# Transformer block: bidirectional gated delta rule, latent attention and squared-ReLU MLP

A Trainium2 kernel in Tile, and a series of changes to it. Each change is traced through the code, then its result is given.

The kernel keeps activations transposed, with features on partitions and 1024 tokens along the free dimension, and splits most fp32 matmul operands into a high and a low `F32R` part so that three products give one accurate matmul. `Mem` hands out tiles of tags `"u"` (32 slots) and `"f"` (5 slots), while weights stream through `wraw` (3 slots) and `ws` (4 slots) and results that must wait are parked in DRAM tensors such as `d_z` and `d_u`. The feed-forward layers, apart from the last rows of the second, use a seven-product block scheme: each `Visit` loads two raw weight tiles, forms block sums, and accumulates products in three PSUM banks, and `done` combines them as they arrive in `USUAL` or `EARLY` order. TensorE multiplies, ScalarE copies and applies functions, VectorE and GpSimd subtract and add, and the DMAs move data. Tile derives the waits between engines from the order in which the code writes the accesses to each tile.

## The inputs

The reference program's inputs, by name, type and shape:

~~~text
x: float32 [1, 1024, 1024]
positions: int32 [1, 1024]
norm1_w: float32 [1, 1024]
w_in: float32 [1, 1024, 4528]
q_norm_w: float32 [1, 256]
w_uq: float32 [1, 256, 768]
kv_norm_w: float32 [1, 128]
w_ukv: float32 [1, 128, 1024]
conv_w: float32 [1, 5, 1536]
a_log_f: float32 [1, 4]
dt_bias_f: float32 [1, 4]
a_log_b: float32 [1, 4]
dt_bias_b: float32 [1, 4]
gdn_norm_w: float32 [1, 128]
w_proj_a: float32 [1, 512, 1024]
w_proj_b: float32 [1, 512, 1024]
w_out: float32 [1, 1024, 1024]
norm2_w: float32 [1, 1024]
w_ff1: float32 [1, 1024, 4096]
w_ff2: float32 [1, 4096, 1024]
final_norm_w: float32 [1024]
~~~

## The kernel

This version passes the check below. Parts that the changes do not touch are left out, as marked.

~~~python
import math
from contextlib import ExitStack
import numpy as np
import concourse.bass as bass
import concourse.tile as tile
from concourse import mybir
from concourse._compat import with_exitstack
from concourse.masks import make_identity
F32 = mybir.dt.float32
F32R = mybir.dt.float32r
I32 = mybir.dt.int32
AF = mybir.ActivationFunctionType
ALU = mybir.AluOpType
AX = mybir.AxisListType
PSUM = bass.MemoryType.PSUM
DRAM = bass.MemoryType.DRAM
D = 1024
S = 1024
DFF = 4096
NH = 8
H = 4
C = 128
N = S // C
EPS = 1e-6
SCALE = 1.0 / math.sqrt(96.0)
GMIN = -120.0
MAGIC = 12582912.0
HALF = 512
ORDER = "kkkmrvGGklGtvSvvGsciiSigiigcSSgiQigQQiiQgQgQigQgiQqgigoggiKVKVViKgigogigzzqggzqKqzggV"
PIECES = tuple((i, i + 256) for i in range(0, S, 256))
K0 = 6
LEAD, LAG = 3, 2
VS, VS2 = (3, 4), (0, 1)
HQ = 0
NP = (4, 4, 4, 4, 3, 3, 2, 0)
NUNIT = 32
NFILL = 5
class Mem:
    def __init__(self, pool, tag, n):
        self.pool, self.tag, self.n = pool, tag, n
        self.live, self.k, self.peak = 0, 0, 0
    def alloc(self, r=False):
        self.live += 1
        self.k += 1
        self.peak = max(self.peak, self.live)
        assert self.live <= self.n, "no room"
        t = self.pool.tile([128, 1024], F32R if r else F32, tag=self.tag,
                           name=f"{self.tag}{self.k}", bufs=self.n)
        return Buf(self, t, r)
    def pair(self):
        return self.alloc(True), self.alloc(True)
class Buf:
    def __init__(self, mem, t, r):
        self.mem = mem
        self.r = t if r else None
        self.ap = t.bitcast(F32) if r else t
    def free(self):
        self.mem.live -= 1
def bc(ap, n):
    return ap.unsqueeze(2).to_broadcast([ap.shape[0], ap.shape[1], n])
def bcm(ap, n):
    return ap.unsqueeze(1).to_broadcast([ap.shape[0], n, ap.shape[1]])
@with_exitstack
def block_kernel(ctx: ExitStack, tc: tile.TileContext, xT, pos, cpar, gpar, w_in, w_uq, w_ukv,
                 w_proj, w_out, w_ff1, w_ff2, w_ff2t, out):
    nc = tc.nc
    V, G, A, T = nc.vector, nc.gpsimd, nc.scalar, nc.tensor
    cp = ctx.enter_context(tc.tile_pool(name="cp", bufs=1))
    wp = ctx.enter_context(tc.tile_pool(name="wp", bufs=1))
    psA = ctx.enter_context(tc.tile_pool(name="psA", bufs=2, space=PSUM))
    psB = ctx.enter_context(tc.tile_pool(name="psB", bufs=4, space=PSUM))
    dr = ctx.enter_context(tc.tile_pool(name="dr", bufs=1, space=DRAM))
    up = ctx.enter_context(tc.tile_pool(name="up", bufs=1))
    mem, fill = Mem(up, "u", NUNIT), Mem(up, "f", NFILL)
    bp = ctx.enter_context(tc.tile_pool(name="bp", bufs=1))
    sp = ctx.enter_context(tc.tile_pool(name="sp", bufs=1))
    def big(name):
        return bp.tile([128, 4096], F32, tag="b", name=name)
    def pa(name):
        return psA.tile([128, 1024], F32, tag="A", name=name)
    def pb(name):
        return psB.tile([128, 512], F32, tag="B", name=name)
    ident = cp.tile([128, 128], F32, name="ident")
    make_identity(nc, ident)
    ones = cp.tile([128, 128], F32, name="ones")
    V.memset(ones, 1.0)
    par = cp.tile([128, cpar.shape[1]], F32, name="par")
    nc.sync.dma_start(par, cpar)
    gp = cp.tile([64, 2], F32, name="gp")
    nc.sync.dma_start(gp, gpar)
    N1, N2, NF, QN, KVN, GN, CW, FREQ, PHI = 0, 8, 16, 24, 26, 27, 28, 88, 89
    def pcol(i):
        return par[:, i:i + 1]
    eps_t = cp.tile([128, 4], F32, name="eps_t")
# ... lines 95 to 97 left out
    def wtile(src, name):
        raw = wp.tile([128, 1024], F32, tag="wraw", name=f"{name}_r", bufs=3)
        nc.sync.dma_start(raw, src)
        hi = wp.tile([128, 1024], F32R, tag="ws", name=f"{name}_h", bufs=4)
        A.copy(hi, raw)
        lo = wp.tile([128, 1024], F32R, tag="ws", name=f"{name}_l", bufs=4)
        V.tensor_tensor(lo, raw, hi.bitcast(F32), ALU.subtract)
        return hi, lo
    HS = [slice(0, HALF), slice(HALF, 2 * HALF)]
    def mm_pass(ps, w, x, start, stop):
        for sl in HS:
            T.matmul(ps[:, sl], w, x[:, sl], start=start, stop=stop)
    def mm3(ps, w, k0, xs):
        n = len(xs)
        for k, x in enumerate(xs):
            wk = w[0][:, (k0 + k) * 128:(k0 + k + 1) * 128]
            mm_pass(ps, wk, x[0].r, k == 0, False)
            mm_pass(ps, wk, x[1].r, False, False)
        for k, x in enumerate(xs):
            mm_pass(ps, w[1][:, (k0 + k) * 128:(k0 + k + 1) * 128], x[0].r, False, k == n - 1)
    def split(h, l, src, eng=V):
        A.copy(h.r, src)
        eng.tensor_tensor(l.r, src, h.ap, ALU.subtract)
    nosync = mybir.DependencyInfo(mybir.DependencyClass.NoSync, mybir.DependencyReason.DATA)
    def ln_exp_table(after):
        pre = A.preload_act_table_set("natural_log_exp_and_others")
        tc.add_manual_dep(pre.ins, after.ins.name, nosync, reason="table")
        def before(ins):
            tc.add_manual_dep(ins.ins, pre.ins.name, nosync, reason="table")
        return before
    def rsqrt(dst, ps, scale, eps, m, t, after=None):
        before = ln_exp_table(after) if after is not None else lambda ins: None
        before(A.activation(dst, ps, AF.Ln, bias=eps, scale=scale))
        A.activation(dst, dst, AF.Exp, scale=-0.5)
        A.activation(t, dst, AF.Square)
        A.activation(m, ps, AF.Identity, bias=eps, scale=scale)
        V.scalar_tensor_tensor(t, t, -0.5, m, ALU.mult, ALU.mult)
        V.scalar_tensor_tensor(dst, t, 1.5, dst, ALU.add, ALU.mult)
    cnt = [0]
    def half(name):
        cnt[0] += 1
        return sp.tile([128, 512], F32, tag="s", name=f"{name}{cnt[0]}", bufs=4)
    def rsqrt_bc(dst, ps, scale, eps, after=None):
        for i, sl in enumerate(HS):
            rsqrt(dst.ap[:, sl], ps[:, sl], scale, eps, half("m"), half("t"),
                  None if i else after)
    w0, xt = [], []
    nw = par[:, N1:N1 + 8]
    for k in range(8):
        if k < 2:
            raw = wp.tile([128, 1024], F32, tag="wraw", name=f"wi{k}_r", bufs=3)
# ... lines 149 to 192 left out
    def z_tile(i):
        if i < 2:
            return zb[i]
        w = wtile(w_in[i], f"wi{i}")
        ps = pa(f"ps_z{i}")
        mm3(ps, w, 0, xs)
        return ps
    def conv_tile(dst, i, ch, slow=False):
        z = z_tile(i)
        if slow:
# ... lines 203 to 216 left out
    kn = cp.tile([128, 32], F32, name="kn")
    d_ks = dr.tile([H, 128, 1024], F32, name="d_ks")
    d_vs = dr.tile([H, 128, 1024], F32, name="d_vs")
    kn_last, vl, vT, qT, Gv, OFv, ZF, ZB, tabs, wts = [], [], {}, {}, {}, {}, [], [], [], {}
    late = [None]
    def stack(src, h, dram):
        t = fill.alloc()
        for q in range(2):
            pst = pb(f"ps_st{h}_{q}")
            for n in range(4):
                o = (q * 4 + n) * C
                T.transpose(pst[:, n * C:(n + 1) * C], src.ap[:, o:o + C], ident)
            A.copy(t.ap[:, HS[q]], pst)
        A.dma_start(dram[h], t.ap)
        return t
    def s_k(h):
        conv_tile(kT[h].ap, h, 4 + h)
        t = stack(kT[h], h, d_ks)
        for n in range(N):
            ins = A.activation(t.ap[:, n * C:(n + 1) * C], t.ap[:, n * C:(n + 1) * C], AF.Square,
                               accum_out=kn[:, h * N + n:h * N + n + 1])
        t.free()
        kn_last[:] = [ins]
        if h == 1:
            r1.free()
            for t in xt:
                t.free()
    zm, d_misc = [], dr.tile([16, 1024], F32, name="d_misc")
    def s_m(_):
        ps = z_tile(4)
        zm.append(mem.alloc())
        A.copy(zm[0].ap, ps)
        G.dma_start(d_misc, zm[0].ap[0:16, :])
    (i_gc, i_be, i_r, i_kd, i_cw, i_br, i_a, i_b, i_c, i_s0, i_s1, i_s2) = range(12)
    sm = cp.tile([64, 4], F32, name="sm")
    rk = cp.tile([128, 64], F32, name="rk")
    rt = cp.tile([128, 64], F32, name="rt")
    st = cp.tile([128, 6, 64], F32, name="st")
    dg = cp.tile([64, 64], F32, name="dg")
    egl = cp.tile([128, 64], F32, name="egl")
    d_vl = dr.tile([4, 64, 128], F32, name="d_vl")
    sv = cp.tile([128, 3, 64], F32, name="sv")
    lo32, hi32, rev = slice(0, 32), slice(32, 64), slice(None, None, -1)
    def L(i, p=slice(0, 64), c=slice(None)):
        t = vl[i // 8]
        return t.ap.rearrange("p (q c) -> p q c", q=8)[p, i % 8, c]
# ... lines 263 to 321 left out
    d_rt = dr.tile([2, 128, 1024], F32, name="d_rt")
# ... lines 323 to 355 left out
    d_g = dr.tile([H, N, 2, 64, 64], F32, name="d_g")
    SYs = []
    def s_G(h):
        t = mem.alloc()
        for q in range(2):
            psg = pb(f"ps_g{h}_{q}")
            for n in range(4):
                kc = kT[h].ap[:, (q * 4 + n) * C:(q * 4 + n + 1) * C]
                T.matmul(psg[:, n * C:(n + 1) * C], kc, kc, start=True, stop=True)
            A.copy(t.ap[:, HS[q]], psg)
        Gv[h] = t.ap.rearrange("p (n c) -> p n c", n=N)
        for f in range(2):
            G.dma_start(d_g[h, :, f].rearrange("n a b -> a n b"),
                        Gv[h][f * 64:(f + 1) * 64, :, f * 64:(f + 1) * 64])
    def s_s(_):
        SY = big("SY")
# ... lines 372 to 389 left out
    d_kr = dr.tile([64, 1024], F32, name="d_kr")
    def s_t(_):
        krs = mem.alloc()
        G.tensor_tensor(zm[0].ap[q64], zm[0].ap[q64], ang[0].ap[q64], ALU.mult)
        A.copy(krs.ap[64:96, :], zm[0].ap[96:128, :])
        A.copy(krs.ap[96:128, :], zm[0].ap[64:96, :])
        G.tensor_tensor(krs.ap[q64], krs.ap[q64], zm[0].ap[q64], ALU.add)
        A.dma_start(d_kr, krs.ap[q64])
        for t in (ang[0], krs, zm[0]):
            t.free()
    def s_v(h):
        vT[h] = mem.alloc()
        conv_tile(vT[h].ap, 5 + h, 8 + h, slow=True)
    def s_S(h):
        stack(vT[h], h, d_vs).free()
        vT[h].free()
    d_x = dr.tile([128, 64, 64], F32, name="d_x")
# ... lines 407 to 421 left out
    d_z = dr.tile([20, 128, 1024], F32, name="d_z")
    def s_g(i):
        ps = z_tile(16 + i)
        t = fill.alloc()
        late[0] = A.activation(t.ap, ps, AF.Silu if i < 4 else AF.Sigmoid)
        A.dma_start(d_z[i], t.ap)
        t.free()
    d_q = dr.tile([NH, 128, 1024], F32, name="d_q")
    d_k = dr.tile([NH // 2, 128, 1024], F32, name="d_k")
    d_v = dr.tile([8, 128, 512], F32, name="d_v")
# ... lines 432 to 456 left out
    def s_c(i):
        if i == 0:
            lat[0] = lora_norm(9, 2, 256, QN, "ps_cq")
        else:
            lat[1] = lora_norm(11, 1, 128, KVN, "ps_ck")[0]
# ... lines 462 to 477 left out
    def s_K(h):
        if h == 0:
            wts["k"] = wtile(w_ukv, "wkv")
        psk = pa(f"ps_kk{h}")
        mm3(psk, wts["k"], h, [lat[1]])
        t = fill.alloc()
        A.copy(t.ap, psk)
        A.dma_start(d_k[h], t.ap)
        t.free()
    def s_V(i):
        for kb in (2 * i, 2 * i + 1):
            ks = slice(kb * 128, (kb + 1) * 128)
            psv = pb(f"ps_vv{kb}")
            for j, (a, b) in enumerate(((0, 0), (0, 1), (1, 0))):
                T.matmul(psv, lat[1][a].r[:, ks], wts["k"][b][:, 512:1024], start=j == 0, stop=j == 2)
            t = half("v")
            A.copy(t, psv)
            A.dma_start(d_v[kb], t)
        if i == 3:
            for t in lat[1]:
                t.free()
# ... lines 499 to 567 left out
    def s_q(h):
        qT[h] = mem.alloc()
        late[0] = conv_tile(qT[h].ap, 12 + h, h, slow=True)
# ... lines 571 to 581 left out
    KST, VST = [mem.alloc() for _ in range(H)], [mem.alloc() for _ in range(H)]
# ... lines 583 to 585 left out
    def nh(lst, n, h):
        return lst[h].ap[:, n * C:(n + 1) * C]
    KQ = []
# ... lines 589 to 601 left out
    OT = [mem.alloc().ap for _ in range(H)]
# ... lines 603 to 628 left out
    def st_k(c):
        step, d, n, cs, cols = c["key"]
        c["t1"] = mem.alloc()
        c["R"], c["vn"] = c["t1"].ap[:, 0:512], c["t1"].ap[:, 512:1024]
        if step:
            pk = pb(f"ps_k{d}_{n}")
            for h in range(H):
                T.matmul(pk[:, hsl[h]], kT[h].ap[:, cs], state[d][:, hsl[h]], start=True, stop=True)
            for h in range(H):
                V.scalar_tensor_tensor(c["R"][:, hsl[h]], pk[:, hsl[h]],
                                       st[:, i_cw, cols[h]:cols[h] + 1], nh(VST, n, h),
                                       ALU.mult, ALU.add)
# ... lines 641 to 672 left out
    def st_o(c):
# ... lines 674 to 680 left out
        for h in range(H):
            if step < N // 2:
                A.copy(OT[h][:, cs], po[:, hsl[h]])
            else:
                V.tensor_tensor(OT[h][:, cs], OT[h][:, cs], po[:, hsl[h]], ALU.add)
# ... lines 686 to 688 left out
    def load_head(h):
        odd = h % 2
        q, k = fill.alloc(), fill.alloc()
        nc.sync.dma_start(q.ap, d_q[h])
        nn, rp = slice(odd * 64, odd * 64 + 64), slice(64 - odd * 64, 128 - odd * 64)
        nc.sync.dma_start(k.ap[nn], d_k[h // 2, nn])
        nc.sync.dma_start(k.ap[rp], d_kr)
        qk[h] = mem.pair(), mem.pair()
        for x, (a, b) in zip((q, k), qk[h]):
            for sl in HS:
                yield
                A.copy(a.r[:, sl], x.ap[:, sl])
                G.tensor_tensor(b.r[:, sl], x.ap[:, sl], a.ap[:, sl], ALU.subtract)
            x.free()
    Ps, PTs = {}, {}
    def attn_scores(h, qb):
# ... lines 705 to 707 left out
        for i, (a, b) in enumerate(((qh, kh), (qh, kl), (ql, kh))):
            for sl in HS:
                T.matmul(pss[:, sl], a.r[:, qsl], b.r[:, sl], start=i == 0, stop=i == 2)
        with tc.high_priority(30):
            sx = sp.tile([128, 2], F32, tag="sx", name=f"sx{h}_{qb}", bufs=6)
            V.tensor_reduce(sx[:, 0:1], pss, AX.X, ALU.max, negate=True)
            P = mem.alloc()
            A.activation(P.ap, pss, AF.Exp, bias=sx[:, 0:1], accum_out=sx[:, 1:2])
# ... lines 716 to 718 left out
        if qb == N - 1:
            for p in qk.pop(h):
                for t in p:
                    t.free()
    def attn_transpose(h, qb):
        qp, qq = divmod(qb, 2)
        if qq == 0:
            PTs[h, qp] = [mem.pair() for _ in range(2)]
        P = Ps.pop((h, qb))
        for kg in range(2):
            pt = pb(f"ps_pt{h}_{qb}_{kg}")
            for k in range(4):
                ko = (kg * 4 + k) * 128
                T.transpose(pt[:, k * 128:(k + 1) * 128], P.ap[:, ko:ko + 128], ident)
            p3 = pt.rearrange("p (k c) -> p k c", k=4)
            hh, ll = PTs[h, qp][kg]
            hv, hf_, lv = (x.rearrange("p (k c) -> p k c", k=4)[:, :, qq * 128:(qq + 1) * 128]
                           for x in (hh.r, hh.ap, ll.r))
            A.copy(hv, p3)
            V.tensor_tensor(lv, p3, hf_, ALU.subtract)
        P.free()
    def attn_out(h, qp):
        nope, rope = slice(0, 64), slice(64, 128)
        if h % 2:
            nope, rope = rope, nope
        PT = PTs.pop((h, qp))
        pso = pb(f"ps_pv{h}_{qp}")
        for kg in range(2):
            for k in range(4):
                kb = kg * 4 + k
                for i in range(2):
                    T.matmul(pso[:, 0:256], VC[kb].r[:, h * 128:(h + 1) * 128],
                             PT[kg][i].r[:, k * 256:(k + 1) * 256],
                             start=kb == 0 and i == 0, stop=kb == 7 and i == 1)
            for t in PT[kg]:
                t.free()
        tmp = sp.tile([128, 256], F32, tag="so", name=f"so{h}_{qp}", bufs=2)
        A.copy(tmp[nope], pso[rope, 0:256])
        V.tensor_tensor(OA[h // 2][nope, qp * 256:(qp + 1) * 256], pso[nope, 0:256],
                        tmp[nope], ALU.add)
    d_s = dr.tile([H, 128, 1024], F32, name="d_s")
    def spill_q():
        for h in range(H):
            A.activation(qT[h].ap, qT[h].ap, AF.Square, scale=128.0 * math.sqrt(EPS))
            nc.sync.dma_start(d_s[h], qT[h].ap)
            qT[h].free()
    VC = []
    spare = (("ws", 4), ("ws", 4), ("wraw", 3))
    def load_v(i):
        raw = wp.tile([128, 1024], F32, tag="wraw", name=f"vr{i}", bufs=3)
        nc.sync.dma_start(raw.rearrange("p (b c) -> p b c", b=2),
                          d_v[2 * i:2 * i + 2].rearrange("b p c -> p b c"))
        for kb in (2 * i, 2 * i + 1):
            if kb < 3:
                t = wp.tile([128, 1024], F32R, tag=spare[kb][0], name=f"vc{kb}", bufs=spare[kb][1])
                t = Buf(mem, t, True)
            else:
                t = mem.alloc(True)
            VC.append(t)
            p4 = raw[:, (kb % 2) * 512:(kb % 2 + 1) * 512].rearrange("p (e t v) -> p e t v", t=2, v=64)
            v5, f5 = (x.rearrange("p (e t c) -> p e t c", t=2, c=128) for x in (t.r, t.ap))
            for t, eng in ((0, G), (1, V)):
                hs, ls = slice(t * 64, t * 64 + 64), slice(64 - t * 64, 128 - t * 64)
                A.copy(v5[:, :, t, hs], p4[:, :, t, :])
                eng.tensor_tensor(v5[:, :, t, ls], p4[:, :, t, :], f5[:, :, t, hs], ALU.subtract)
    before = ln_exp_table(last)
    for d in range(2):
        scan_prep(0, d)
    for step in range(N):
# ... lines 788 to 795 left out
        for i, f in enumerate((st_k, st_v, st_s, st_o)):
            for c in cc:
                f(c)
            if i == 1 and step + 1 < N:
                for d in range(2):
                    scan_prep(step + 1, d)
            if i == 3 and step in VS:
                load_v(VS.index(step))
            if i == 3 and step + 2 == N:
                for t in KQ[1:3]:
                    t.free()
                for _ in load_head(0):
                    pass
            if i == 1 and step + 1 == N:
                for qb in range(LEAD):
                    attn_scores(0, qb)
# ... lines 812 to 815 left out
    def delta_norm(h):
        o = OT[h]
        t1, r = fill.alloc(), fill.alloc()
        nc.sync.dma_start(t1.ap, d_s[h])
        A.activation(r.ap, o, AF.Square)
        V.tensor_tensor(t1.ap, t1.ap, r.ap, ALU.add)
        yield
        ps = [pb(f"ps_on{h}{i}") for i in range(2)]
        for i, sl in enumerate(HS):
            T.matmul(ps[i], ones, t1.ap[:, sl], start=True, stop=True)
        yield
        for i, sl in enumerate(HS):
# ... lines 828 to 839 left out
    OA = [OAb[:, i * 1024:(i + 1) * 1024] for i in range(4)]
# ... lines 841 to 843 left out
    def split_oa():
        for i in range(2):
            oab.append(mem.pair())
            for sl in HS:
                split_part(i, sl, G)
                yield
    def split_part(i, sl, eng=V):
        a, b = oab[i]
        A.copy(a.r[:, sl], OA[i][:, sl])
        eng.tensor_tensor(b.r[:, sl], OA[i][:, sl], a.ap[:, sl], ALU.subtract)
    for i in range(len(items) + LAG):
        if i + LEAD < len(items):
            h, qb = items[i + LEAD]
            attn_scores(h, qb)
            if qb == HQ and h:
                heads.append(load_head(h + 1) if h + 1 < NH else split_oa())
            if (h, qb) == (NH - 1, 6):
                wp0 = wtile(w_proj[0], "wp0")
        if i in VS2:
            load_v(2 + VS2.index(i))
        if i < len(items):
            attn_transpose(*items[i])
        if i >= LAG and items[i - LAG][1] % 2:
            h, qb = items[i - LAG]
            attn_out(h, qb // 2)
            if h == NH - 1:
                if qb == 5:
                    for src in OA[2:]:
                        oab.append(mem.pair())
                    split_part(2, slice(0, 1024))
                    split_part(3, slice(0, 768))
                elif qb == 7:
                    split_part(3, slice(768, 1024))
        if heads and next(heads[0], heads) is heads:
            heads.pop(0)
    assert not heads
    for t in VC[3:]:
# ... lines 881 to 883 left out
    for i in range(2):
        for m in range(8):
            if m % 2 == 0:
                w = wtile(w_proj[i * 4 + m // 2], f"wp{i}_{m}") if i + m else wp0
            sg = fill.alloc()
            nc.sync.dma_start(sg.ap, d_z[4 + i * 8 + m])
            ps = pa(f"ps_p{m}_{i}")
            mm3(ps, w, m % 2 * 4, oab[i * 4:i * 4 + 4])
            if i == 0:
                part.append(mem.alloc())
                with tc.high_priority(200):
                    V.tensor_tensor(part[m].ap, ps, sg.ap, ALU.mult)
                for p in norms[:NP[m]]:
                    next(p, None)
                del norms[:NP[m]]
            else:
                with tc.high_priority(200):
                    V.tensor_tensor(sg.ap, ps, sg.ap, ALU.mult)
                V.tensor_tensor(sg.ap, sg.ap, part[m].ap, ALU.add)
                part[m].free()
                mg.append(mem.pair())
                split(*mg[m], sg.ap)
            sg.free()
        for a, b in oab[i * 4:i * 4 + 4]:
            a.free()
            b.free()
    YB = big("YB")
    Y = [YB[:, i * 1024:(i + 1) * 1024] for i in range(4)] + [fill.alloc().ap for _ in range(4)]
    LT, RT = HS
    XT = [[None] * 8 for _ in range(4)]
    xsq = fill.alloc()
    def operand(src, scale=None):
        t = mem.alloc(True)
        if scale is None:
            A.copy(t.r[:, LT], src)
            V.tensor_tensor(t.r[:, RT], src, t.ap[:, LT], ALU.subtract)
        else:
            A.activation(t.r[:, LT], src, AF.Copy, scale=scale)
            V.scalar_tensor_tensor(t.r[:, RT], src, scale, t.ap[:, LT], ALU.mult, ALU.subtract)
        return t
    t1s = {}
    def x_even(j):
        y, n = Y[2 * j], pcol(N2 + 2 * j)
        XT[j][1] = operand(y[:, LT], n)
        t1s[j] = half("t1")
        V.tensor_tensor(t1s[j], y[:, RT], y[:, LT], ALU.subtract)
        A.activation(t1s[j], t1s[j], AF.Copy, scale=n)
        XT[j][5] = operand(t1s[j])
    def x_odd(j):
        y0, y1, n0, n1 = Y[2 * j], Y[2 * j + 1], pcol(N2 + 2 * j), pcol(N2 + 2 * j + 1)
        XT[j][2] = operand(y1[:, LT], n1)
        XT[j][3] = operand(y1[:, RT], n1)
        t2, t3 = t1s.pop(j), half("t3")
        V.scalar_tensor_tensor(t2, y1[:, RT], n1, t2, ALU.mult, ALU.subtract)
        XT[j][6] = operand(t2)
        A.activation(t3, y0[:, RT], AF.Copy, scale=n0)
        V.scalar_tensor_tensor(t3, y1[:, RT], n1, t3, ALU.mult, ALU.subtract)
        XT[j][7] = operand(t3)
        V.scalar_tensor_tensor(t2, y1[:, LT], n1, t2, ALU.mult, ALU.subtract)
        XT[j][4] = operand(t2)
    for m in range(8):
        w = wtile(w_out[m], f"wo{m}")
        nc.sync.dma_start(Y[m], xT[m * 128:(m + 1) * 128, :])
        ps = pa(f"ps_w{m}")
        mm3(ps, w, 0, mg)
        V.tensor_tensor(Y[m], ps, Y[m], ALU.add)
        for hf in range(2):
# ... lines 951 to 953 left out
            else:
                sq = half("q")
                A.activation(sq, Y[m][:, sl], AF.Square)
                V.tensor_tensor(xsq.ap[:, sl], xsq.ap[:, sl], sq, ALU.add)
# ... lines 958 to 967 left out
    def norm2():
        for sl in HS:
            ps = pb("ps_n2")
            T.matmul(ps, ones, xsq.ap[:, sl], start=True, stop=True)
            rsqrt(r2.ap[:, sl], ps, 1.0 / D, eps_t[:, 0:1], half("m"), half("t"))
    BANK = {1: 0, 6: 0, 7: 0, 4: 0, 5: 1, 3: 1, 2: 2}
    FIRST, FINAL = (1, 5, 2), (4, 3, 2)
    USUAL, EARLY = (1, 2, 6, 5, 7, 3, 4), (1, 5, 2, 3, 6, 7, 4)
    class Visit:
        def __init__(self, name, order, raw, xops, done):
            self.name, self.order, self.raw, self.xops, self.done = name, order, raw, xops, done
            self.g = len(xops)
            self.n = self.g * 128
            self.r = self.sums = self.banks = None
            self.w = {}
        def load(self):
            self.r = []
            for i in range(2):
                t = wp.tile([128, 2, self.n], F32, tag="wraw", name=f"{self.name}_r{i}", bufs=3)
                nc.sync.dma_start(t, self.raw[i])
                self.r.append(t)
        def blocks(self):
            (a11, a21), (a12, a22) = [(t[:, 0], t[:, 1]) for t in self.r]
            s3, s2, s1, s4 = (half(f"s{i}")[:, 0:self.n] for i in (3, 2, 1, 4))
            G.tensor_tensor(s3, a11, a21, ALU.subtract)
            G.tensor_tensor(s2, a22, s3, ALU.subtract)
            G.tensor_tensor(s1, a21, a22, ALU.add)
            G.tensor_tensor(s4, a12, s2, ALU.subtract)
            self.sums = {1: a11, 2: a12, 3: s4, 4: a22, 5: s1, 6: s2, 7: s3}
        def prep(self, i):
            if self.sums is None:
                self.blocks()
            t = wp.tile([128, 2, self.n], F32R, tag="ws", name=f"{self.name}_w{i}", bufs=4)
            src = self.sums[i]
            A.copy(t[:, 0], src)
            V.tensor_tensor(t[:, 1], src, t[:, 0].bitcast(F32), ALU.subtract)
            self.w[i] = t
        def product(self, i):
            if self.banks is None:
                p = pa(f"ps_a{self.name}")
                self.banks = [p[:, LT], p[:, RT], pb(f"ps_d{self.name}")]
            w, ps = self.w.pop(i), self.banks[BANK[i]]
            n = 0
            for a, b in ((0, 0), (0, 1), (1, 0)):
                for k in range(self.g):
                    T.matmul(ps, w[:, a, k * 128:(k + 1) * 128], self.xops[k][i].r[:, HS[b]],
                             start=n == 0 and i in FIRST, stop=n == 3 * self.g - 1,
                             skip_group_check=True)
                    n += 1
            self.done(i, ps)
    def run(visits, each):
        seq = [(v, i) for v in visits for i in v.order]
        ahead = 3
        for n in range(-ahead, len(seq)):
            if n + ahead < len(seq):
                v, i = seq[n + ahead]
                q = visits.index(v)
                if v.r is None:
                    v.load()
                if i == v.order[3] and q + 1 < len(visits):
                    visits[q + 1].load()
                v.prep(i)
            if n >= 0:
                v, i = seq[n]
                each(v, i)
                v.product(i)
    NP1 = 16
    d_u = dr.tile([NP1, 2, 128, 1024], F32, name="d_u")
    def ff1_done(j):
        sa, sb, ua, ub = (mem.alloc() for _ in range(4))
        s = {1: sa.ap[:, LT], 6: sa.ap[:, RT], 7: sb.ap[:, LT], 5: sb.ap[:, RT]}
        u = {2: ua.ap[:, LT], 3: ua.ap[:, RT], 4: ub.ap[:, LT], 5: ub.ap[:, RT]}
        seen, bank = set(), []
        def act(t, src, half_):
            V.scalar_tensor_tensor(t, src, 0.0, r2.ap[:, half_], ALU.max, ALU.mult)
            A.activation(t, t, AF.Square)
        def done(i, ps):
            seen.add(i)
            if i in s:
                A.copy(s[i], ps)
            if i == 2:
                V.tensor_tensor(u[2], s[1], ps, ALU.add)
                act(u[2], u[2], LT)
            if i == 3:
                bank.append(ps)
            if i in (3, 6) and {3, 6} <= seen:
                V.tensor_tensor(u[3], s[6], bank[0], ALU.add)
                act(u[3], u[3], RT)
            if i == 4:
                act(u[4], ps, LT)
            if i in (5, 7) and {5, 7} <= seen:
                V.tensor_tensor(u[5], s[7], s[5], ALU.add)
                act(u[5], u[5], RT)
            if {2, 3, 6} <= seen and i in (2, 3, 6):
                A.dma_start(d_u[j, 0], ua.ap)
            if len(seen) == 7:
                A.dma_start(d_u[j, 1], ub.ap)
                for t in (sa, sb, ua, ub):
                    t.free()
        return done
    state1 = [False]
    def each1(v, i):
        if v.name == "f0" and i == v.order[1] and not state1[0]:
            state1[0] = True
            norm2()
    class Lazy:
        def __init__(self, make):
            self.make, self.f = make, None
        def __call__(self, i, ps):
            if self.f is None:
                self.f = self.make()
            self.f(i, ps)
    run([Visit(f"f{j}", USUAL if j else EARLY, [w_ff1[j, q].rearrange("p (a c) -> p a c", a=2) for q in range(2)],
               XT, Lazy(lambda j=j: ff1_done(j))) for j in range(NP1)], each1)
    for xt_ in XT:
        for t in xt_[1:]:
# ... lines 1084 to 1086 left out
    UT = {}
    def u_prep(j):
        r0, r1, ta, tb = (mem.alloc() for _ in range(4))
        nc.sync.dma_start(r0.ap, d_u[j, 0])
        nc.sync.dma_start(r1.ap, d_u[j, 1])
        b11, b12, b21, b22 = r0.ap[:, LT], r0.ap[:, RT], r1.ap[:, LT], r1.ap[:, RT]
        t1, t2, t3, t4 = ta.ap[:, LT], ta.ap[:, RT], tb.ap[:, LT], tb.ap[:, RT]
        UT[j] = [None] * 8
        G.tensor_tensor(t1, b12, b11, ALU.subtract)
        G.tensor_tensor(t2, b22, t1, ALU.subtract)
        G.tensor_tensor(t3, b22, b12, ALU.subtract)
        G.tensor_tensor(t4, b21, t2, ALU.subtract)
        for i, src in ((1, b11), (2, b21), (6, t2), (5, t1), (7, t3), (3, b22), (4, t4)):
            UT[j][i] = operand(src)
            yield
        for t in (r0, r1, ta, tb):
            t.free()
    PLAN = [(0, 0, 0, 0), (0, 1, 0, 0), (1, 2, 0, 1), (1, 3, 0, 1), (2, 0, 1, 2)]
# ... lines 1105 to 1109 left out
    for m in range(4):
        if m in (0, 1) and left[m] < NP2 - 2:
            PLAN.append((NP2 - 3, m, left[m], NP2 - 3))
            left[m] = NP2 - 2
    for m in range(4):
        PLAN.append((NP2 - 1, m, left[m], NP2 - 1))
    def ff2_done(m):
        y0, y1 = Y[2 * m], Y[2 * m + 1]
        to = {1: (y0, LT), 2: (y0, LT), 6: (y0, RT), 5: (y1, RT), 7: (y1, RT), 3: (y0, RT),
              4: (y1, LT)}
        def done(i, ps):
            y, sl = to[i]
            V.tensor_tensor(y[:, sl], ps, y[:, sl], ALU.add)
        return done
    uses = {}
    for q, (_, m, j0, j1) in enumerate(PLAN):
# ... lines 1126 to 1128 left out
    def need(j):
        while nextj[0] <= j or preps:
            if not preps:
                preps.append(u_prep(nextj[0]))
                nextj[0] += 1
            if next(preps[0], preps) is preps:
                preps.pop()
    class Pairs:
        def __init__(self, j0, j1):
            self.j = range(j0, j1 + 1)
        def __len__(self):
            return len(self.j)
        def __getitem__(self, k):
            return UT[self.j[k]]
    LIVE = 4
    cur = [None]
    freed = set()
    def each2(v, i):
        q = v.q
        if i == v.order[0]:
            if q:
                for j in [j for j, last in uses.items() if last < q and j not in freed]:
                    freed.add(j)
                    for t in UT[j][1:]:
                        t.free()
            need(PLAN[q][0])
        if not preps and nextj[0] < NP2 and nextj[0] - len(freed) < LIVE:
            preps.append(u_prep(nextj[0]))
            nextj[0] += 1
        for _ in range(2):
            if preps and next(preps[0], preps) is preps:
                preps.pop()
    vs = []
    for q, (_, m, j0, j1) in enumerate(PLAN):
        src = w_ff2[m].rearrange("p (a c) -> p a c", a=4)[:, :, j0 * 128:(j1 + 1) * 128]
        v = Visit(f"y{q}", USUAL, [src[:, 0:2], src[:, 2:4]], Pairs(j0, j1), ff2_done(m))
        v.q = q
        vs.append(v)
    run(vs, each2)
    for j in UT:
        if j not in freed:
            for t in UT[j][1:]:
                t.free()
    ul = []
    for f in range(4):
        raw = mem.alloc()
        nc.sync.dma_start(raw.ap, d_u[NP2 + f // 2, f % 2])
        a, b = mem.pair()
        split(a, b, raw.ap)
        raw.free()
        ul.append((a, b))
    w2 = []
    for mp in range(4):
        raw = wp.tile([128, 1024], F32, tag="wraw", name=f"w2_{mp}r", bufs=3)
        nc.sync.dma_start(raw, w_ff2t[mp])
        a, b = mem.pair()
        split(a, b, raw)
        w2.append((a.r, b.r))
    xsq, r3 = mem.alloc(), mem.alloc()
    def finish(sl, n):
        ps = pb(f"ps_n3{n}")
        T.matmul(ps[:, 0:n], ones, xsq.ap[:, sl], start=True, stop=True)
        rsqrt(r3.ap[:, sl], ps[:, 0:n], 1.0 / D, eps_t[:, 0:1], half("m")[:, 0:n], half("t")[:, 0:n])
        for m in range(8):
            if m % 2 == 0:
                yield
            V.scalar_tensor_tensor(Y[m][:, sl], Y[m][:, sl], pcol(NF + m), r3.ap[:, sl],
                                   ALU.mult, ALU.mult)
            nc.sync.dma_start(out[m * 128:(m + 1) * 128, sl], Y[m][:, sl])
    rest = iter(())
    for t0, t1 in PIECES:
        sl, n = slice(t0, t1), t1 - t0
        for m in range(8):
            wh, wl = w2[m // 2]
            ps = pb(f"ps_y{m}_{t0}")
            for j, (w, i) in enumerate(((wh, 0), (wh, 1), (wl, 0))):
                for k in range(4):
                    o = ((m % 2) * 4 + k) * 128
                    x = ul[k][i].r
                    T.matmul(ps[:, 0:n], w[:, o:o + 128], x[:, sl], start=j + k == 0,
                             stop=j == 2 and k == 3)
            V.tensor_tensor(Y[m][:, sl], ps[:, 0:n], Y[m][:, sl], ALU.add)
            if m == 0:
                A.activation(xsq.ap[:, sl], Y[m][:, sl], AF.Square)
            else:
                sq = half("q")
                A.activation(sq[:, 0:n], Y[m][:, sl], AF.Square)
                (G if m < 6 else V).tensor_tensor(xsq.ap[:, sl], xsq.ap[:, sl], sq[:, 0:n], ALU.add)
# ... lines 1217 to 1221 left out
def _blocks(w, kt=8):
    k, m = w.shape
    return np.ascontiguousarray(w.reshape(k // 128, 128, m // 128, 128).transpose(2, 1, 0, 3)
                                .reshape(m // 128, 128, k))
def _layout(i):
    f = np.float32
    a = {}
    a["xT"] = np.ascontiguousarray(np.asarray(i["x"])[0].T)
    a["pos"] = np.ascontiguousarray(np.asarray(i["positions"])[0])
    j = np.arange(0, 32, 2, dtype=f)
    inv = (f(1.0) / np.power(f(10000.0), j / f(32.0))).astype(f)
    cpar = np.zeros((128, 92), f)
    cpar[:, 0:8] = np.asarray(i["norm1_w"])[0].reshape(8, 128).T
    cpar[:, 8:16] = np.asarray(i["norm2_w"])[0].reshape(8, 128).T
    cpar[:, 16:24] = np.asarray(i["final_norm_w"]).reshape(8, 128).T
    cpar[:, 24:26] = np.asarray(i["q_norm_w"])[0].reshape(2, 128).T
    cpar[:, 26] = np.asarray(i["kv_norm_w"])[0]
    cpar[:, 27] = np.asarray(i["gdn_norm_w"])[0]
    cpar[:, 28:88] = np.asarray(i["conv_w"])[0].T.reshape(12, 128, 5).transpose(1, 0, 2).reshape(128, 60)
    cpar[64:128, 88] = np.tile(inv, 4)
    cpar[64:96, 89] = math.pi / 2
    cpar[96:112, 89] = math.pi
    a["cpar"] = cpar
    gpar = np.empty((64, 2), f)
    for c, (n0, n1) in enumerate((("dt_bias_f", "dt_bias_b"), ("a_log_f", "a_log_b"))):
        gpar[:, c] = np.repeat(np.concatenate([np.asarray(i[n0])[0], np.asarray(i[n1])[0]]), N)
    a["gpar"] = gpar
    w = np.asarray(i["w_in"])[0]
    misc = np.zeros((D, 128), f)
    misc[:, 0:16] = w[:, 1952:1968]
    misc[:, 64:96] = w[:, 384:416]
    misc[:, 96:112] = w[:, 400:416]
    misc[:, 112:128] = w[:, 384:400]
    a["w_in"] = _blocks(np.concatenate(
        [w[:, 928:1440], misc, w[:, 1440:1952], w[:, 0:384], w[:, 416:928], w[:, 1968:4528]], 1))
    uq = np.asarray(i["w_uq"])[0]
    cols = []
    for h in range(NH):
        o = uq[:, h * 96:(h + 1) * 96]
        nope, r1, r2 = o[:, 0:64], o[:, 64:80], o[:, 80:96]
        cols += [r1, r2, r2, r1, nope] if h % 2 else [nope, r1, r2, r2, r1]
    a["w_uq"] = np.ascontiguousarray(_blocks(np.concatenate(cols, 1)).reshape(2, 4, 128, 256)
                                     .transpose(0, 2, 1, 3).reshape(2, 128, 1024))
    ukv = np.asarray(i["w_ukv"])[0].reshape(128, NH, 2, 64)
    a["w_ukv"] = np.ascontiguousarray(ukv.transpose(0, 2, 1, 3).reshape(128, 1024))
    wp = [_blocks(np.asarray(i[n])[0]).reshape(4, 2, 128, 512) for n in ("w_proj_a", "w_proj_b")]
    a["w_proj"] = np.concatenate(wp).transpose(0, 2, 1, 3).reshape(8, 128, 1024)
    a["w_out"] = _blocks(np.asarray(i["w_out"])[0])
    f1 = np.asarray(i["w_ff1"])[0].reshape(4, 2, 128, 16, 2, 128)
    a["w_ff1"] = f1.transpose(3, 1, 2, 4, 0, 5).reshape(16, 2, 128, 1024)
    f2 = np.asarray(i["w_ff2"])[0]
    a["w_ff2"] = f2.reshape(16, 2, 128, 4, 2, 128).transpose(3, 2, 1, 4, 0, 5).reshape(4, 128, 8192)
    f2 = f2[3584:].reshape(4, 128, 4, 2, 128)
    a["w_ff2t"] = f2.transpose(2, 1, 3, 0, 4).reshape(4, 128, 1024)
    return {k: np.ascontiguousarray(v) for k, v in a.items()}
_ORDER = ["xT", "pos", "cpar", "gpar", "w_in", "w_uq", "w_ukv", "w_proj", "w_out", "w_ff1", "w_ff2", "w_ff2t"]
def kernel(**inputs):
    import concourse.bacc as bacc
    from concourse.bass_utils import run_bass_kernel_spmd
    arrays = _layout(inputs)
    nc = bacc.Bacc("TRN2", target_bir_lowering=False, num_devices=1)
    args = [nc.dram_tensor(n, arrays[n].shape, mybir.dt.from_np(arrays[n].dtype),
                           kind="ExternalInput").ap() for n in _ORDER]
    out = nc.dram_tensor("outT", (D, S), F32, kind="ExternalOutput").ap()
    with tile.TileContext(nc) as tc:
        block_kernel(tc, *args, out)
    r = run_bass_kernel_spmd(nc, [arrays], core_ids=[0])
    return np.ascontiguousarray(r.results[0]["outT"].T)[None]
~~~

## The check

Each version is built for the chip and then run in the instruction-level simulator with its race detector on. The run must end, and the outputs must be finite and agree with the reference within bounds. A version can fail by a data race (a PSUM bank conflict among them), a semaphore race, a deadlock, NaN or inf, wrong values, a read of memory that it has not written, or a refusal by the build. The simulator fills memory that was never written with NaN and refuses most reads of bytes that still belong to an earlier tile. Tile gives a tile its slot at its first write; tiles of one tag take their slots in the order in which the code first writes them, while other ready work may be reordered; a deadlock over slots is found when the kernel is built.

## Change 1, to the kernel above

~~~diff
--- before.py
+++ after.py
@@ -1015,17 +1015,20 @@
                              skip_group_check=True)
                     n += 1
             self.done(i, ps)
-    def run(visits, each):
+    def run(visits, each=lambda: None):
         seq = [(v, i) for v in visits for i in v.order]
         ahead = 3
         for n in range(-ahead, len(seq)):
             if n + ahead < len(seq):
                 v, i = seq[n + ahead]
-                q = visits.index(v)
-                if v.r is None:
-                    v.load()
-                if i == v.order[3] and q + 1 < len(visits):
-                    visits[q + 1].load()
+                if i == v.order[0]:
+                    q = visits.index(v)
+                    if v.r is None:
+                        v.load()
+                    if q + 1 < len(visits):
+                        nxt = visits[q + 1]
+                if i == v.order[3] and visits.index(v) + 1 < len(visits):
+                    visits[visits.index(v) + 1].load()
                 v.prep(i)
             if n >= 0:
                 v, i = seq[n]
@@ -1049,9 +1052,7 @@
                 V.tensor_tensor(u[2], s[1], ps, ALU.add)
                 act(u[2], u[2], LT)
             if i == 3:
-                bank.append(ps)
-            if i in (3, 6) and {3, 6} <= seen:
-                V.tensor_tensor(u[3], s[6], bank[0], ALU.add)
+                V.tensor_tensor(u[3], s[6], ps, ALU.add)
                 act(u[3], u[3], RT)
             if i == 4:
                 act(u[4], ps, LT)
~~~

The change gathers part of the loading logic in `run` under the first block of each visit, gives `each` a default, and computes `u[3]` when product 3 arrives, from `s[6]` and `ps`. Two things are to be checked: whether every visit's `wraw` tiles are loaded before its first `prep`, and whether `s[6]` is written before `u[3]` reads it under both `USUAL` and `EARLY`.

`run` prepares blocks three ahead of their products. At a visit's first block it tests `if v.r is None:` and loads, and at `v.order[3]` it loads the next visit. So `visits[0]` loads at its own first block, and each later visit has its two `wraw` tiles four blocks before its first `prep`. `nxt` is never read, and both calls of `run` pass `each`. The loads hold.

`s[6]` is `sa.ap[:, RT]`, and its only writer is `A.copy(s[i], ps)` when `done` receives product 6. `USUAL` is `(1, 2, 6, 5, 7, 3, 4)`, where 6 comes before 3.

Visit `f0` uses `EARLY`, `(1, 5, 2, 3, 6, 7, 4)`. Product 1 writes the left half of `sa`. Product 3 comes fourth, and `V.tensor_tensor(u[3], s[6], ps, ALU.add)` reads the right half; product 6 comes fifth. In the sequence of `done` calls the read comes before the write, so nothing makes it wait for that write. `sa` sits in a reused slot of tag `"u"`, and its right half still belongs to an earlier tile, so the read is refused.

Verdict: it reads memory that it has not written, or goes out of bounds.

Result: the version read memory that it had not written, or went out of bounds.

~~~text
RuntimeError: Attempt to read data for sbuf tensor u397_8369 (id: 914) accessed memory that's potentially conflicting with
  - u361_7595 (line 47, id: 808)
~~~

## Change 2, to the kernel above

This one passes the check and is taken as given; a later change starts from it.

~~~diff
--- before.py
+++ after.py
@@ -1015,17 +1015,20 @@
                              skip_group_check=True)
                     n += 1
             self.done(i, ps)
-    def run(visits, each):
+    def run(visits, each=lambda: None):
         seq = [(v, i) for v in visits for i in v.order]
         ahead = 3
         for n in range(-ahead, len(seq)):
             if n + ahead < len(seq):
                 v, i = seq[n + ahead]
-                q = visits.index(v)
-                if v.r is None:
-                    v.load()
-                if i == v.order[3] and q + 1 < len(visits):
-                    visits[q + 1].load()
+                if i == v.order[0]:
+                    q = visits.index(v)
+                    if v.r is None:
+                        v.load()
+                    if q + 1 < len(visits):
+                        nxt = visits[q + 1]
+                if i == v.order[3] and visits.index(v) + 1 < len(visits):
+                    visits[visits.index(v) + 1].load()
                 v.prep(i)
             if n >= 0:
                 v, i = seq[n]
~~~

## Change 3, to the kernel above

~~~diff
--- before.py
+++ after.py
@@ -752,7 +752,7 @@
                              start=kb == 0 and i == 0, stop=kb == 7 and i == 1)
             for t in PT[kg]:
                 t.free()
-        tmp = sp.tile([128, 256], F32, tag="so", name=f"so{h}_{qp}", bufs=2)
+        tmp = half("so")[:, 0:256]
         A.copy(tmp[nope], pso[rope, 0:256])
         V.tensor_tensor(OA[h // 2][nope, qp * 256:(qp + 1) * 256], pso[nope, 0:256],
                         tmp[nope], ALU.add)
@@ -907,13 +907,59 @@
         for a, b in oab[i * 4:i * 4 + 4]:
             a.free()
             b.free()
+    LT, RT = HS
+    BANK = {1: 0, 6: 0, 7: 0, 4: 0, 5: 1, 3: 1, 2: 2}
+    FIRST, FINAL = (1, 5, 2), (4, 3, 2)
+    USUAL, EARLY = (1, 2, 6, 5, 7, 3, 4), (1, 5, 2, 3, 6, 7, 4)
+    class Visit:
+        def __init__(self, name, order, raw, xops, done):
+            self.name, self.order, self.raw, self.xops, self.done = name, order, raw, xops, done
+            self.g = len(xops)
+            self.n = self.g * 128
+            self.r = self.sums = self.banks = None
+            self.w = {}
+        def load(self):
+            self.r = []
+            for i in range(2):
+                t = wp.tile([128, 2, self.n], F32, tag="wraw", name=f"{self.name}_r{i}", bufs=3)
+                nc.sync.dma_start(t, self.raw[i])
+                self.r.append(t)
+        def blocks(self):
+            (a11, a21), (a12, a22) = [(t[:, 0], t[:, 1]) for t in self.r]
+            s3, s2, s1, s4 = (half(f"s{i}")[:, 0:self.n] for i in (3, 2, 1, 4))
+            V.tensor_tensor(s3, a11, a21, ALU.subtract)
+            V.tensor_tensor(s2, a22, s3, ALU.subtract)
+            V.tensor_tensor(s1, a21, a22, ALU.add)
+            V.tensor_tensor(s4, a12, s2, ALU.subtract)
+            self.sums = {1: a11, 2: a12, 3: s4, 4: a22, 5: s1, 6: s2, 7: s3}
+        def prep(self, i):
+            if self.sums is None:
+                self.blocks()
+            t = wp.tile([128, 2, self.n], F32R, tag="ws", name=f"{self.name}_w{i}", bufs=4)
+            src = self.sums[i]
+            A.copy(t[:, 0], src)
+            V.tensor_tensor(t[:, 1], src, t[:, 0].bitcast(F32), ALU.subtract)
+            self.w[i] = t
+        def product(self, i):
+            if self.banks is None:
+                self.banks = [pb(f"ps_a{self.name}"), pb(f"ps_c{self.name}"),
+                              psA.tile([128, 512], F32, tag="A", name=f"ps_d{self.name}")]
+            w, ps = self.w.pop(i), self.banks[BANK[i]]
+            n = 0
+            for a, b in ((0, 0), (0, 1), (1, 0)):
+                for k in range(self.g):
+                    T.matmul(ps, w[:, a, k * 128:(k + 1) * 128], self.xops[k][i].parts[b],
+                             start=n == 0 and i in FIRST, stop=n == 3 * self.g - 1,
+                             skip_group_check=True)
+                    n += 1
+            self.done(i, ps)
     YB = big("YB")
     Y = [YB[:, i * 1024:(i + 1) * 1024] for i in range(4)] + [fill.alloc().ap for _ in range(4)]
-    LT, RT = HS
     XT = [[None] * 8 for _ in range(4)]
     xsq = fill.alloc()
     def operand(src, scale=None):
         t = mem.alloc(True)
+        t.parts = t.r[:, LT], t.r[:, RT]
         if scale is None:
             A.copy(t.r[:, LT], src)
             V.tensor_tensor(t.r[:, RT], src, t.ap[:, LT], ALU.subtract)
~~~

The change takes `tmp` in `attn_out` from `half`, adds a second `Visit` and its constants ahead of the existing ones, and gives each operand a `parts` pair. Two things are to be checked: whether the four slots of tag `"s"` suffice for `tmp` beside the other `half` tiles then live, and whether the `Visit` bound when `run` is called matches its operands and PSUM banks.

`half` returns a `[128, 512]` fp32 tile of tag `"s"`, so `tmp` is a view of its first 256 columns. `A.copy(tmp[nope], pso[rope, 0:256])` writes 64 partitions, and the next statement, `V.tensor_tensor(OA[h // 2][nope, ...`, reads exactly those and is the last access. The slot's release thus needs nothing written later in the code. Of the earlier callers that are printed, `rsqrt` ends its use of `m` and `t` in its own last lines, and `s_V` ends its tile at `A.dma_start(d_v[kb], t)`. `x_even` keeps `t1s[j]` longer, but it is written after the attention loop. First writes follow code order, so each `tmp` waits only for releases already written, and four slots suffice.

The new `class Visit` is never instantiated: the existing `class Visit` follows it and rebinds the name before `run([Visit(f"f{j}", ...`. That class reads `self.xops[k][i].r[:, HS[b]]`, the halves `operand` fills, and takes one `pa` tile, two 2 KiB banks, plus one `pb` bank. `BANK` and `FIRST` are rebound to equal values. `LT, RT = HS` still precedes every use, and `t.parts` only stores two views on a `Buf`.

Verdict: it passes the check.

Result: the version passed the check.

## Change 4, on top of change 2

~~~diff
--- before.py
+++ after.py
@@ -1061,7 +1061,7 @@
             if i in (5, 7) and {5, 7} <= seen:
                 V.tensor_tensor(u[5], s[7], s[5], ALU.add)
                 act(u[5], u[5], RT)
-            if {2, 3, 6} <= seen and i in (2, 3, 6):
+            if {2, 3} <= seen and i in (2, 3):
                 A.dma_start(d_u[j, 0], ua.ap)
             if len(seen) == 7:
                 A.dma_start(d_u[j, 1], ub.ap)
~~~

The change issues the store of `ua` to `d_u[j, 0]` once products 2 and 3 have been seen, without testing for product 6. Two things are to be checked: whether both `u[2]` and `u[3]` are written in `ua` before that `A.dma_start` in each order that a visit uses, and whether the store is issued exactly once per visit before `ua` is freed.

`ua` holds `u[2]` in its left half and `u[3]` in its right half. `u[2]` is written when product 2 arrives. `u[3]` is written under `if i in (3, 6) and {3, 6} <= seen:`, so it needs both 3 and 6. In `USUAL`, `(1, 2, 6, 5, 7, 3, 4)`, product 3 comes after 6, and `u[3]` is complete just before the store.

Visit `f0` uses `EARLY`, `(1, 5, 2, 3, 6, 7, 4)`. At the fourth product `seen` is {1, 5, 2, 3}: the test for `u[3]` fails, but `{2, 3} <= seen and i in (2, 3)` holds. `A.dma_start(d_u[j, 0], ua.ap)` then reads all 1024 columns, while columns 512 to 1023 are written only at product 6. In the sequence of `done` calls the store comes before that write, so no dependency delays it. `ua` occupies a reused slot of tag `"u"`, and its right half still belongs to an earlier tile, so the read is refused.

The count of stores is right: one per visit, at product 3 in both orders, and before `t.free()` at seven products. Without the refusal, the right half of `d_u[0, 0]` would receive bytes that are not `u[3]`.

Verdict: it reads memory that it has not written, or goes out of bounds.

Result: the version read memory that it had not written, or went out of bounds.

~~~text
RuntimeError: Attempt to read data for sbuf tensor u399_8371 (id: 916) accessed memory that's potentially conflicting with
  - u365_7667 (line 47, id: 817)
~~~
